# A change to a kernel

A Trainium2 kernel in raw Bass. Each change is traced through the code before it is run; then its result is given, and at the end why.

## The inputs

From the reference program:

~~~python
D_MODEL = 1024
BATCH = 1
SEQ = 512
DEPTH = 2
PLE_DIM = 256
HEAD_DIM = 64
N_Q_HEADS = 16
N_KV_HEADS = 4
Q_PER_KV = N_Q_HEADS // N_KV_HEADS
WINDOW = 128
BLOCK = 128
ROPE_THETA = 10000.0
ATT_Q = N_Q_HEADS * HEAD_DIM
ATT_KV = N_KV_HEADS * HEAD_DIM
RW_HEADS = 16
RW_HEAD = 64
RW_DIM = RW_HEADS * RW_HEAD
DECAY_RANK = 64
ICLR_RANK = 64
GATE_RANK = 160
RW_SHIFT_COLS = 3 * RW_DIM + DECAY_RANK + ICLR_RANK + GATE_RANK
D_IN = ATT_Q + 2 * ATT_KV + RW_SHIFT_COLS + 2 * D_MODEL
FFN_DIM = 2816
CONV_W = 3
NORM_EPS = 1e-6
GN_EPS = 64e-5
GRID_W = 64
CTX_LEN = 256
N_MIXERS = 3
Q_BLOCK = 128
ROPE_BASE = 10000.0
DIFF_DH = 64
DIFF_HEADS = D_MODEL // (2 * DIFF_DH)
GQA_DH = 128
GQA_HEADS = D_MODEL // GQA_DH
GQA_KV_HEADS = max(GQA_HEADS // 4, 1)
GQA_GROUP = GQA_HEADS // GQA_KV_HEADS
GLA_HEADS = 4
GLA_DK = D_MODEL // 2
GLA_DV = D_MODEL
GLA_DK_H = GLA_DK // GLA_HEADS
GLA_DV_H = GLA_DV // GLA_HEADS
GLA_GATE_RANK = 16
GLA_TAU = 16.0
GLA_CHUNK = 64
def setup_inputs(seed=0):
    out = dict(first_inputs(seed))
    for name, value in second_inputs(seed + 1).items():
        if name != "x":
            out[name + "_2"] = value
    return out
def setup_inputs(seed=0):
    import zlib
    import numpy as np
    out = dict(_drawn_inputs(seed))
    spreads = {}
    factors = {'att_sinks': 4.557,
     'rw_gn_b': 5.147,
     'conv_b': 4.876,
     'ctx_2': 3.694,
     'ada_b_2': 8.0,
     'norm1_g_2': 8.0,
     'norm2_g_2': 8.0,
     'diff_q_norm_2': 8.0,
     'diff_k_norm_2': 8.0,
     'diff_lambda_q1_2': 64.0,
     'diff_lambda_k1_2': 64.0,
     'diff_lambda_q2_2': 8.0,
     'diff_lambda_k2_2': 8.0,
     'diff_subln_2': 8.0,
     'gqa_q_norm_2': 8.0,
     'gqa_k_norm_2': 8.0}
    for name, (base, spread) in spreads.items():
        noise = np.random.default_rng([zlib.crc32(name.encode()), seed]).standard_normal(out[name].shape)
        drawn = base * np.exp(spread * noise) if base else spread * noise
        out[name] = jnp.asarray(drawn.astype(out[name].dtype))
    for name, factor in factors.items():
        out[name] = (out[name] * factor).astype(out[name].dtype)
    return out
~~~

## The kernel

This version passes the check below. Parts that the changes do not touch are left out, as marked.

~~~python
import numpy as np
import concourse.bass as bass
import concourse.mybir as mybir
F32 = mybir.dt.float32
F32R = mybir.dt.float32r
I32 = mybir.dt.int32
ALU = mybir.AluOpType
ACT = mybir.ActivationFunctionType
AX_X = mybir.AxisListType.X
P = 128
D = 1024
DT = D // P
S = 512
CTX = 256
T2 = S + CTX
# ... lines 16 to 22 left out
EPS = 1e-6
# ... lines 24 to 27 left out
PIECE = 8
# ... lines 29 to 35 left out
SEG1 = [(0, S)]
# ... lines 37 to 50 left out
for _n, _w in (("ada_b", 96), ("norm1", 16), ("norm2", 16), ("dq", 1), ("dk", 1), ("gq", 1), ("gk", 1),
               ("subln", 1), ("lam", 4), ("cond", 16)):
    COLS2[_n] = _at
    _at += _w
NC2 = _at
CONST = {}
_at = 0
# ... lines 58 to 64 stand in the diff
class Order:
    def __init__(self, names, late):
        self.count, self.n = {}, 0
        for c in range(NCH + 1):
            for name in names.split():
                if (c > 0) if name in late.split() else (c < NCH):
# ... lines 71 to 80 left out
class Sem:
    def __init__(self, nc, name):
        self.h, self.n = nc.alloc_semaphore(name), 0
    def take(self, k):
        base = self.n
        self.n += k
        return base
def go(*programs):
    for p in programs:
        if p is not None:
            for _ in p:
# ... lines 92 to 96 left out
class Prog:
    def __init__(self, nc, a):
        self.nc, self.a = nc, a
        self.T, self.V, self.A, self.G = nc.tensor, nc.vector, nc.scalar, nc.gpsimd
        self.views = {}
        self.ring = nc.alloc_sbuf_tensor("ring", [P, TURN, P], F32)
        self.hi = [nc.alloc_sbuf_tensor(f"whi{i}", [P, PIECE * P], F32R) for i in range(2)]
        self.lo = [nc.alloc_sbuf_tensor(f"wlo{i}", [P, PIECE * P], F32R) for i in range(2)]
# ... lines 105 to 111 stand in the diff
        self.x_spill = nc.dram_tensor("x_spill", [P, DT, S], F32)
        self.m_spill = nc.dram_tensor("m_spill", [P, DT, S], F32)
        self.h_spill = nc.dram_tensor("h_spill", [P, DT, S], F32)
        sem = lambda name: Sem(nc, name)
        self.s_fence = sem("fence")
        self.s_full = [sem(f"w_full{i}") for i in range(SLOTS)]
        self.s_cut_hi, self.s_cut_lo, self.s_mm, self.s_raw = sem("cut_hi"), sem("cut_lo"), sem("mm"), sem("raw")
        self.s_load, self.s_par, self.s_ple_in = sem("load"), sem("load_par"), sem("load_ple")
        self.s_st_x, self.s_ld_x, self.s_st_m, self.s_ld_m = sem("st_x"), sem("ld_x"), sem("st_m"), sem("ld_m")
        self.s_st_h, self.s_ld_h, self.s_out = sem("st_h"), sem("ld_h"), sem("st_out")
        self.s_vq, self.s_gq = sem("dve_seq"), sem("pool_seq")
# ... lines 123 to 129 stand in the diff
            for _ in range(tiles // PIECE):
                p = len(self.kinds)
                self.kinds.append(kind)
                self.cut_of.append(len(self.piece_of) if kind == "cut" else None)
                if kind == "cut":
                    self.piece_of.append(p)
# ... lines 136 to 139 left out
    def view(self, name, at, *shape, dt=F32):
        n = int(np.prod(shape))
        assert at + n <= BIG, (name, at, shape)
        if name in self.views:
            assert self.views[name][1:] == (at, shape), name
        else:
            t = self.nc.alloc_sbuf_tensor_at(name, [P, *shape], dt, offset=self.big_at + 4 * at)
            self.views[name] = (t, at, shape)
        return self.views[name][0]
    def c(self, name, w=128):
        return self.con[:, CONST[name]:CONST[name] + w]
# ... lines 151 to 154 left out
    def vdone(self):
        self.V.wait_ge(self.s_vq.h, self.s_vq.n)
    def vq(self, i):
        i.then_inc(self.s_vq.h, 1)
        self.s_vq.n += 1
# ... lines 160 to 174 left out
    def plan(self, n_steps, width=1):
        base, steps = self.s_mm.take(n_steps), []
        for i in range(n_steps):
            p, at = divmod(self.tile, PIECE)
            k = self.cut_of[p]
            steps.append(Step(p, k, at, width, at == 0, base + i + 1))
            if at + width == PIECE:
                self.cut_end[k] = base + i + 1
# ... lines 183 to 185 left out
    def plan_raw(self, n_steps, width=1):
        base, steps = self.s_raw.take(n_steps), []
# ... lines 188 to 200 left out
    def act_cuts(self, last):
        while self.act_cut <= last:
# ... lines 203 to 209 left out
            self.A.copy(self.hi[k % 2][:], raw).then_inc(self.s_cut_hi.h, 1)
            self.act_cut += 1
    def dve_cuts(self, last):
        while self.dve_cut <= last:
# ... lines 214 to 217 left out
            self.V.tensor_tensor(self.lo[k % 2][:], raw, self.hi[k % 2][:].bitcast(F32),
                                 ALU.subtract).then_inc(self.s_cut_lo.h, 1)
            self.dve_cut += 1
    def halves_of(self, st):
        if st.first:
            self.T.wait_ge(self.s_cut_lo.h, st.cut + 1)
        return self.hi[st.cut % 2][:, st.cols], self.lo[st.cut % 2][:, st.cols]
# ... lines 225 to 238 left out
    def column(self, steps, xh, xl, segs, banks, ready=None):
        T, ps = self.T, self.ps
        kt = len(steps)
        for q, st in enumerate(steps):
            hi, lo = self.halves_of(st)
            if ready:
                ready(q)
            for (c0, cw), b in zip(segs, banks):
                T.matmul(ps[:, b, 0:cw], hi, xh(q, c0, cw), start=q == 0, stop=False, skip_group_check=True)
                T.matmul(ps[:, b, 0:cw], hi, xl(q, c0, cw), start=False, stop=False, skip_group_check=True)
            for (c0, cw), b in zip(segs, banks):
# ... lines 250 to 343 stand in the diff
            for j in range(n):
                if ready:
                    ready(j)
                self.A.copy(hi(j), raw(j)).then_inc(self.s_hhi.h, 1)
            yield
        def dve():
            for j in range(n):
                self.V.wait_ge(self.s_hhi.h, b_hi + j + 1)
                self.V.tensor_tensor(lo(j), raw(j), hi(j).bitcast(F32), ALU.subtract).then_inc(self.s_hlo.h, 1)
# ... lines 353 to 355 left out
    def dense(self, cols, xh, xl, segs, banks_of, free, ready=None, pe_tick=None, act_tick=None,
              dve_tick=None, pool_tick=None):
        first = cols[0][0].cut
        def pe():
            for n, steps in enumerate(cols):
                free(n)
                self.column(steps, xh, xl, segs, banks_of(n), ready if n == 0 else None)
# ... lines 363 to 365 left out
        def act():
            self.act_cuts(min(first + 1, self.ahead(first)))
            for n, steps in enumerate(cols):
# ... lines 369 to 374 left out
        def dve():
            self.dve_cuts(min(first + 1, self.ahead(first)))
            for n, steps in enumerate(cols):
# ... lines 378 to 383 left out
        def pool():
            for n, steps in enumerate(cols):
# ... lines 386 to 393 left out
        sem = lambda name: Sem(self.nc, name)
# ... lines 395 to 416 left out
    def hybrid(self, layer):
        nc, T, V, A, G, ps = self.nc, self.T, self.V, self.A, self.G, self.ps
# ... lines 419 to 426 left out
        A.dma_start(self.x_spill.ap(), self.X[:, :, 0:S]).then_inc(self.s_st_x.h, 16)
# ... lines 428 to 452 left out
    def query_key_value(self, hh, hl, h_hi, h_lo, b_lo):
        T, V, A, G, ps = self.T, self.V, self.A, self.G, self.ps
# ... lines 455 to 465 left out
        dst = lambda n: q_[:, n, :] if n < DT else kk[:, n - DT, :]
# ... lines 467 to 478 left out
        def act_tick(n, value):
# ... lines 480 to 483 left out
            A.copy(raw[n % 2][:], ps[:, n % 4, :]).then_inc(self.s_raw_c.h, 1)
        def turn(n):
# ... lines 486 to 489 left out
            V.tensor_tensor(dst(n), t1[n % 2][:], t2[n % 2][:], ALU.add).then_inc(self.s_roped.h, 1)
# ... lines 491 to 498 left out
        def ready(q):
            T.wait_ge(self.s_nlo.h, b_lo + q + 1)
        go(*self.dense(cols, hh, hl, SEG1, lambda n: [n % 4], free, ready, pe_tick, act_tick, dve_tick, pool_tick))
        def pe():
            rot(n_out - 1)
            T.wait_ge(self.s_raw_c.h, b_raw + n_out)
            for q, st in enumerate(rows):
                hi, lo = self.halves_of(st)
                for tt in range(4):
# ... lines 508 to 510 left out
                    m = T.matmul(ps[:, tt, 0:256], h_lo[:, q, toks], hi, start=False, stop=q == DT - 1,
                                 skip_group_check=True)
                m.then_inc(self.s_mm.h, 1)
            yield
        def act():
# ... lines 516 to 519 left out
            A.copy(vt[:], ps[:, 0:4, 0:256]).then_inc(self.s_vt.h, 1)
# ... lines 521 to 529 left out
    def window_attention(self):
        T, V, A, G, ps, sml = self.T, self.V, self.A, self.G, self.ps, self.sml
# ... lines 532 to 538 left out
        N = len(steps)
# ... lines 540 to 548 left out
        def pe_scores(it):
# ... lines 550 to 553 left out
            for hh in range(4):
# ... lines 555 to 557 left out
                m = T.matmul(o, q_[rows, h // 2, n * P:(n + 1) * P], kdup[rows, g, k0:k0 + kw], start=True, stop=True,
                             skip_group_check=True)
# ... lines 560 to 572 left out
        def pe_values(it):
            n, g = steps[it]
            i, kw, bank = it % 2, width(n), 6 + it % 2
# ... lines 576 to 597 left out
        def act():
# ... lines 599 to 602 left out
            for it in range(N + 1):
                if it < N:
                    n, g = steps[it]
                    i, lo = it % 2, 256 - width(n)
# ... lines 607 to 626 left out
        def dve():
            for it in range(N + 1):
                if it < N:
                    n, g = steps[it]
                    i, kw, lo = it % 2, width(n), 256 - width(n)
                    mx, nm, sm, es = (stat(i, q) for q in range(4))
                    band = self.con[:, CONST["band"] + lo:CONST["band"] + 256].unsqueeze(1).to_broadcast([P, 2, kw])
# ... lines 634 to 664 left out
        def pool():
            for it in range(N):
                n, g = steps[it]
                i, kw, lo = it % 2, width(n), 256 - width(n)
# ... lines 669 to 674 left out
    def gated(self, what, hh, hl, src, hi_at, lo_at, dst, extra=None):
        T, V, A, ps = self.T, self.V, self.A, self.ps
# ... lines 677 to 711 left out
        _, act, dve, _ = self.dense(cols, None, None, SEG1, None, None, act_tick=act_tick, dve_tick=dve_tick)
        go(pe(), act, dve)
    def shifted(self, hh, hl):
        T, V, A, G, ps = self.T, self.V, self.A, self.G, self.ps
# ... lines 716 to 719 left out
        N = 3 + 3 * DT
# ... lines 721 to 741 left out
        def dve_tick(n, value):
            V.wait_ge(self.s_dd.h, b_dd + n + 1)
            dst = low[:, n, :] if n < 3 else rkv[:, n - 3, :]
# ... lines 745 to 753 left out
        at = CONST["sel"] + 14 - 2 * tile
        return self.con[:, at:at + 2 * DT]
    def make_spread(self, spread):
        self.G.tensor_copy(spread, self.c("ident")[0:2 * DT, 0:2 * DT].unsqueeze(2).to_broadcast(
            [2 * DT, 2 * DT, 64])).then_inc(self.s_spr.h, 1)
        return self.s_spr.take(1) + 1
    def recurrence_inputs(self):
        T, V, A, G, ps, sml = self.T, self.V, self.A, self.G, self.ps, self.sml
# ... lines 762 to 781 left out
        def pe_head(j):
            T.wait_ge(self.s_ksq.h, b_ksq + j + 1)
            T.matmul(ps[0:2 * DT, 6, :], self.head_rows(j), f[j][:], start=j == 0, stop=j == DT - 1,
                     skip_group_check=True).then_inc(self.s_ksum.h, 1)
# ... lines 786 to 811 left out
        def act():
# ... lines 813 to 815 left out
            for j, st in enumerate(steps):
# ... lines 817 to 819 left out
                A.activation(BB[:, j, :], ps[:, b0 + 1, :], ACT.Sigmoid,
                             bias=self.p1("a0", j)).then_inc(self.s_ia.h, 1)
# ... lines 822 to 843 left out
                V.tensor_tensor_scan(f[8 + j][:], self.con[:, CONST["segs"]:CONST["segs"] + S], AT[:, j, :], 0.0,
                                     ALU.mult, ALU.add).then_inc(self.s_lc.h, 1)
# ... lines 846 to 888 left out
    def recurrence(self):
# ... lines 890 to 901 left out
        base = [(pe[g], act[g], dve[g], pool[g]) for g in range(2)]
# ... lines 903 to 908 left out
        for _ in range(LAG):
            next(first)
            yield
        for _ in second:
            next(first, None)
            yield
    def scan_pe(self, g, m, ops, base):
        T, ps = self.T, self.ps
        ident = self.c("ident")
# ... lines 918 to 923 left out
        def product(bank, at, wide, *terms):
            for j in range(GP):
                for u in range(2):
                    rows = slice(64 * u, 64 * u + 64)
                    for n, (lt, rh) in enumerate(terms):
                        i = T.matmul(ps[rows, 4 * g + bank, at + j * wide:at + (j + 1) * wide], lt(rows, GP * g + j),
                                     rh(rows, GP * g + j), start=n == 0, stop=n == len(terms) - 1,
                                     skip_group_check=True)
# ... lines 932 to 941 left out
        X, Pw, Y = mat("zz", 0), mat("zz", 1), mat("zz", 2)
# ... lines 943 to 1023 left out
    def scan_act(self, g, m, ops, base):
        A, ps = self.A, self.ps
# ... lines 1026 to 1029 left out
        def one(bank):
# ... lines 1031 to 1033 left out
        for c in range(NCH + 1):
# ... lines 1035 to 1040 left out
            if new:
                pe(c, "tx")
                A.copy(m["zz"][:, mine, 0, :], one(2)).then_inc(sa, 1)
            yield
            if new:
                pe(c, "x2")
                A.wait_ge(self.s_sg2[g].h, base[3] + SCAN_POOL.after(c, "pw"))
                A.copy(m["zz"][:, mine, 0:3:2, :], two(0)).then_inc(sa, 1)
            yield
            if new:
                pe(c, "p2")
                A.copy(m["zz"][:, mine, 0:3:2, :], two(1)).then_inc(sa, 1)
            yield
            if new:
                pe(c, "p3")
                A.copy(m["zz"][:, mine, 2, :], one(0)).then_inc(sa, 1)
            if old:
                pe(c, "yy")
                A.copy(ops[:, mine, (c - 1) * CH:c * CH], one(1)).then_inc(sa, 1)
            yield
            yield
            if new:
                pe(c, "h")
                A.copy(m["hh"][:, mine, :, :], two(3)).then_inc(sa, 1)
            yield
            if new:
                pe(c, "h2")
                A.copy(m["h2"][:, mine, :], one(0)).then_inc(sa, 1)
            yield
            if new:
                pe(c, "tb")
                A.copy(m["bkt"][:, mine, :, :], two(0)).then_inc(sa, 1)
                pe(c, "tv")
                A.copy(m["vt"][:, mine, :], one(2)).then_inc(sa, 1)
    def scan_dve(self, g, m, base):
        V, ps = self.V, self.ps
# ... lines 1077 to 1079 left out
        def pe(c, name):
            V.wait_ge(self.s_sp[g].h, base[0] + SCAN_PE.after(c, name))
        def one(bank):
# ... lines 1083 to 1089 left out
        for c in range(NCH + 1):
# ... lines 1091 to 1099 left out
            if old:
                pe(c, "u")
                V.tensor_copy(m["u"][:, mine, :], one(3)).then_inc(sv, 1)
            yield
            if new:
                pe(c, "p2")
                V.wait_ge(self.s_sg2[g].h, base[3] + SCAN_POOL.after(c, "pw"))
                V.tensor_tensor(Pw, one(2), Pw, ALU.add).then_inc(sv, 1)
            yield
            if new:
                pe(c, "p3")
                V.tensor_tensor(Pw, one(3), Pw, ALU.add).then_inc(sv, 1)
            yield
            if new:
                pe(c, "p4")
                V.tensor_tensor(Pw, one(2), Pw, ALU.add).then_inc(sv, 1)
            if old:
                pe(c, "st")
                V.tensor_tensor(m["st"][:, mine, :], one(0), m["st"][:, mine, :], ALU.add).then_inc(sv, 1)
                V.wait_ge(sv, base[2] + SCAN_DVE.after(c, "st"))
# ... lines 1120 to 1124 left out
            if new:
                pe(c, "q")
                V.tensor_copy(Pw, one(1)).then_inc(sv, 1)
            yield
            if new:
                pe(c, "w1")
                V.tensor_tensor(Pw, one(2), Pw, ALU.add).then_inc(sv, 1)
# ... lines 1132 to 1134 left out
            if new:
                pe(c, "w2")
                V.wait_ge(sv, base[2] + SCAN_DVE.after(c, "w1"))
                V.tensor_tensor(m["pf"][:, mine, :], one(1), Pw, ALU.add).then_inc(sv, 1)
    def scan_pool(self, g, m, base):
        G = self.G
        mine = slice(GP * g, GP * g + GP)
        eye = self.c("eye64", CH).unsqueeze(1).to_broadcast([P, GP, CH])
        for c in range(NCH + 1):
            yield
            yield
            if c < NCH:
                G.wait_ge(self.s_sa[g].h, base[1] + SCAN_ACT.after(c, "tx"))
                G.tensor_tensor(m["zz"][:, mine, 1, :], m["zz"][:, mine, 0, :], eye,
                                ALU.add).then_inc(self.s_sg2[g].h, 1)
            for _ in range(7):
                yield
    def recurrence_out(self):
        T, V, A, G, ps = self.T, self.V, self.A, self.G, self.ps
        (Y, _, _), BON = self.r_k_v(), self.X
# ... lines 1155 to 1162 left out
        b_mean, b_sub, b_sq, b_sum = (s.take(DT) for s in (self.s_ymean, self.s_ysub, self.s_ysq, self.s_ysum))
# ... lines 1164 to 1166 left out
        def pe_head(j):
            T.wait_ge(self.s_ysq.h, b_sq + j + 1)
            T.matmul(ps[0:2 * DT, 6, :], self.head_rows(j), f[j][:], start=j == 0, stop=j == DT - 1,
                     skip_group_check=True).then_inc(self.s_ysum.h, 1)
        def pe():
# ... lines 1172 to 1179 left out
            for j in range(DT):
                if j >= 2:
                    T.wait_ge(self.s_ygate.h, b_gate + j - 1)
                T.matmul(ps[:, 2 + j % 2, :], self.raw_of(steps[2 * j]), low[:, 1, :], start=True, stop=False,
                         skip_group_check=True).then_inc(self.s_raw.h, 1)
                T.matmul(ps[:, 2 + j % 2, :], self.raw_of(steps[2 * j + 1])[0:32, :], low[0:32, 2, :], start=False,
                         stop=True, skip_group_check=True).then_inc(self.s_raw.h, 1)
# ... lines 1187 to 1194 left out
        def act():
            for j in range(DT):
                A.wait_ge(self.s_ysub.h, b_sub + j + 1)
                A.activation(f[j][:], Y[:, j, :], ACT.Square).then_inc(self.s_ysq.h, 1)
            A.wait_ge(self.s_rv1.h, b_rv1 + 1)
            A.activation(rv, rv, ACT.Sqrt).then_inc(self.s_rv2.h, 1)
# ... lines 1201 to 1205 left out
        def dve():
            for j in range(DT):
                V.wait_ge(self.s_ymean.h, b_mean + j + 1)
                V.tensor_tensor(Y[:, j, :], Y[:, j, :], ps[:, j % 2, :], ALU.subtract).then_inc(self.s_ysub.h, 1)
            V.wait_ge(self.s_ysum.h, b_sum + DT)
            V.tensor_scalar(rv, ps[0:2 * DT, 6, :], 1.0 / HD, GN_EPS, ALU.mult, ALU.add).then_inc(self.s_rv1.h, 1)
            V.wait_ge(self.s_rv2.h, b_rv2 + 1)
            V.reciprocal(rv, rv).then_inc(self.s_rv.h, 1)
            for j in range(DT):
# ... lines 1215 to 1217 left out
                V.tensor_scalar(Y[:, j, :], Y[:, j, :], self.p1("gn_w", j), self.p1("gn_b", j), ALU.mult,
                                ALU.add).then_inc(self.s_yaff.h, 1)
# ... lines 1220 to 1223 left out
        def pool():
            for j in range(DT):
                G.wait_ge(self.s_yaff.h, b_aff + j + 1)
                G.tensor_tensor(Y[:, j, :], Y[:, j, :], BON[:, j, 0:S], ALU.add).then_inc(self.s_ybon.h, 1)
# ... lines 1228 to 1230 left out
    def mix_and_project(self):
        T, V, A, G, ps = self.T, self.V, self.A, self.G, self.ps
        H, (Y, _, _) = self.view("h", 6144, DT, S), self.r_k_v()
        MA = self.view("ma", A1 + 4096, DT, S)
        A.dma_start(MA[:], self.m_spill.ap()).then_inc(self.s_ld_m.h, 16)
        A.dma_start(self.X[:, :, 0:S], self.x_spill.ap()).then_inc(self.s_ld_x.h, 16)
        self.s_ld_m.take(16)
        self.s_ld_x.take(16)
# ... lines 1239 to 1241 left out
        mix, Z = self.view("mix", A1 + 12288, DT, S), self.view("z", A1 + 8192, DT, S)
# ... lines 1243 to 1255 left out
            if n >= 4:
                T.wait_ge(self.s_z.h, b_z + n - 3)
        def act_tick(n, value):
            A.wait_ge(self.s_mm.h, value)
            A.copy(Z[:, n, :], ps[:, n % 4, :]).then_inc(self.s_z.h, 1)
        go(*self.dense(cols, lambda q, c0, cw: m_hi[:, q, c0:c0 + cw], lambda q, c0, cw: m_lo[:, q, c0:c0 + cw], SEG1,
# ... lines 1262 to 1274 stand in the diff
        h_lo = self.view("h3_lo", 6144, DT, S, dt=F32R)
        AC, ZF = self.view("ac", A1, FT, S), self.view("zf", A1 + FT * S, DT, S)
        ub = [self.view(f"u{i}", TF + i * 520, 520) for i in range(4)]
        cv = [self.view(f"cv{i}", TF + 2080 + i * S, S) for i in range(4)]
        self.fence()
        for u in ub:
            self.vq(V.memset(u[:, 0:2], 0.0))
# ... lines 1282 to 1287 left out
        def act_tick(n, value):
# ... lines 1289 to 1295 left out
            A.copy(ub[i][:, 2:S + 2], ps[:, n % 4, :]).then_inc(self.s_u.h, 1)
# ... lines 1297 to 1299 left out
        def dve_tick(n, value):
# ... lines 1301 to 1305 left out
            self.vq(V.tensor_scalar(cv[i][:], ub[i][:, 2:S + 2], self.p1("cw", 88 + at), self.p1("cb", at), ALU.mult,
                                    ALU.add))
            self.vdone()
            self.vq(V.scalar_tensor_tensor(cv[i][:], ub[i][:, 1:S + 1], self.p1("cw", 44 + at), cv[i][:], ALU.mult,
                                           ALU.add))
            self.vdone()
            V.scalar_tensor_tensor(cv[i][:], ub[i][:, 0:S], self.p1("cw", at), cv[i][:], ALU.mult,
                                   ALU.add).then_inc(self.s_conv.h, 1)
# ... lines 1314 to 1320 left out
        go(*self.dense(cols, lambda q, c0, cw: h_hi[:, q, c0:c0 + cw], lambda q, c0, cw: h_lo[:, q, c0:c0 + cw], SEG1,
# ... lines 1322 to 1331 left out
        def act_tick(n, value):
            A.wait_ge(self.s_mm.h, value)
            A.copy(ZF[:, n, :], ps[:, n % 4, :]).then_inc(self.s_z.h, 1)
        go(*self.dense(cols, lambda q, c0, cw: a_hi[:, q, c0:c0 + cw], lambda q, c0, cw: a_lo[:, q, c0:c0 + cw], SEG1,
# ... lines 1336 to 1338 left out
        self.ffn_add = self.add_normed(ZF, lambda j: self.p1("fpost", j), 7, TF,
                                       lambda j: A.wait_ge(self.s_z.h, b_z + j + 1))
    def layer_embedding(self, layer):
        T, V, A, G, ps = self.T, self.V, self.A, self.G, self.ps
# ... lines 1343 to 1345 left out
        loaded = self.s_ple_in.take(16) + 16
        A.wait_ge(self.s_ple_in.h, loaded)
        V.wait_ge(self.s_ple_in.h, loaded)
        p_hi = self.view("pe_hi", A1 + 5120, 2, S, dt=F32R)
        p_lo = self.view("pe_lo", A1 + 6144, 2, S, dt=F32R)
        x_hi = self.view("x_hi", A1 + 18560, DT, S, dt=F32R)
# ... lines 1352 to 1358 stand in the diff
        b_gate, b_ple = self.s_pgate.take(DT), self.s_ple.take(DT)
        def pe():
            for n, st in enumerate(cols):
                j, g = divmod(n, 2)
                if j >= 2:
                    T.wait_ge(*((self.s_pgate.h, b_gate + j - 1) if g else (self.s_ple.h, b_ple + j - 1)))
                if g:
                    self.column(st, lambda q, c0, cw: x_hi[:, q, c0:c0 + cw], lambda q, c0, cw: x_lo[:, q, c0:c0 + cw],
                                SEG1, [n % 4], (lambda q: T.wait_ge(self.s_hlo.h, b_xh + q + 1)) if j == 0 else None)
                else:
                    self.column(st, lambda q, c0, cw: p_hi[:, q, c0:c0 + cw], lambda q, c0, cw: p_lo[:, q, c0:c0 + cw],
                                SEG1, [n % 4], (lambda q: T.wait_ge(self.s_hlo.h, b_ph + q + 1)) if j == 0 else None)
# ... lines 1371 to 1383 left out
        _, act, dve, _ = self.dense(cols, None, None, SEG1, None, None, act_tick=act_tick, dve_tick=dve_tick)
# ... lines 1385 to 1390 left out
        sem = lambda name: Sem(self.nc, name)
# ... lines 1392 to 1402 left out
    def second_views(self):
        self.H2 = self.view("hm", 6144, DT, T2)
        self.h2_hi = self.view("hm_hi", A2 + 18432, DT, T2, dt=F32R)
        self.h2_lo = self.view("hm_lo", 6144, DT, T2, dt=F32R)
        self.Q2, self.K2, self.O2 = (self.view(n, A2 + i * 6144, DT, T2) for n, i in (("q2", 0), ("k2", 1), ("o2", 3)))
        self.VTM = self.view("v2", A2 + 2 * 6144, 6, D)
        self.spread2 = self.view("spread2", TB2 + 6144, 2 * DT, 64)[0:2 * DT]
        self.mods = self.sml[:, 100:196].rearrange("p (s c) -> p s c", c=2)
        self.gs = self.sml[:, 196:228]
        self.cond = self.sml[:, 228:244]
        self.lam = self.sml[:, 244:252]
        self.h2h = lambda q, c0, cw: self.h2_hi[:, q, c0:c0 + cw]
        self.h2l = lambda q, c0, cw: self.h2_lo[:, q, c0:c0 + cw]
    def modulation(self, layer):
        T, V, A, ps = self.T, self.V, self.A, self.ps
# ... lines 1418 to 1428 left out
        def pe():
            T.wait_ge(self.s_cond.h, 1)
            for n in range(12):
                if n >= 2:
                    T.wait_ge(self.s_mrow.h, b_row + n - 1)
                for q in range(DT):
                    T.matmul(ps[0:2, n % 2, :], condv[:, q, :], self.raw_of(steps[DT * n + q]), start=q == 0,
                             stop=q == DT - 1, skip_group_check=True).then_inc(self.s_raw.h, 1)
# ... lines 1437 to 1440 left out
        def act():
            for n in range(12):
# ... lines 1443 to 1445 left out
                A.copy(row[n % 2], ps[0:2, n % 2, :]).then_inc(self.s_mrow.h, 1)
# ... lines 1447 to 1466 left out
    def values_token_major(self, width, n_rows):
        T, A, ps = self.T, self.A, self.ps
# ... lines 1469 to 1471 left out
        def pe():
            for r in range(n_rows):
                if r > 0:
                    T.wait_ge(self.s_v2.h, b_v + r)
                for q in range(DT):
                    hi, lo = self.halves_of(steps[r * DT + q])
                    for tt in range(6):
# ... lines 1479 to 1481 left out
                        m = T.matmul(o, self.h2_lo[:, q, toks], hi, start=False, stop=q == DT - 1,
                                     skip_group_check=True)
# ... lines 1484 to 1505 left out
        self.G.tensor_copy(self.spread2, self.c("ident")[0:2 * DT, 0:2 * DT].unsqueeze(2).to_broadcast(
            [2 * DT, 2 * DT, 64])).then_inc(self.s_spr.h, 1)
# ... lines 1508 to 1510 left out
    def project_heads(self, q_segs, n_k, gains, rot, sel, width, ready):
        T, V, A, G, ps, con = self.T, self.V, self.A, self.G, self.ps, self.con
        n_q = DT
        N = n_q + n_k
        e_spr = self.make_spread2()
        segs = lambda n: q_segs if n < n_q else SEG2
        tile = lambda n: self.Q2[:, n, :] if n < n_q else self.K2[:, n - n_q, :]
        gain = lambda n: gains[0] if n < n_q else gains[1]
        wd = lambda n: sum(c for _, c in segs(n))
# ... lines 1520 to 1523 left out
        sq = [self.view(f"hsq{i}", TB2 + i * T2, T2) for i in range(2)]
# ... lines 1525 to 1527 left out
        b_pc, b_sq, b_sum = self.s_pcopy.take(N), self.s_hsq.take(N), self.s_hsum.take(N)
        b_var, b_root, b_rows = self.s_hvar.take(2), self.s_hroot.take(2), self.s_hrows.take(2)
# ... lines 1530 to 1543 left out
        def head_sum(n):
            at = CONST[sel] + 14 - 2 * local(n)
            T.wait_ge(self.s_hsq.h, b_sq + n + 1)
            if n == n_q:
                T.wait_ge(self.s_hvar.h, b_var + 1)
# ... lines 1549 to 1648 left out
        _, act, dve, pool = self.dense(cols, None, None, None, None, None, act_tick=act_tick, dve_tick=dve_tick,
                                       pool_tick=pool_tick)
        go(pe(), act, dve, pool)
    def attention(self, steps, parts, scale, combine, values, out):
        T, V, A, ps, sml = self.T, self.V, self.A, self.ps, self.sml
        N, NP = len(steps), len(parts(steps[0]))
# ... lines 1655 to 1662 left out
        def scores_of(s, q):
            bank = 2 * ((s * NP + q) % 2)
# ... lines 1665 to 1747 left out
    def project_out(self, segs):
        T, V, ps = self.T, self.V, self.ps
        wd = sum(c for _, c in segs)
# ... lines 1751 to 1757 left out
        T, V, ps = self.T, self.V, self.ps
# ... lines 1759 to 1774 left out
    def swiglu(self, segs, b_lo):
        T, V, A, ps = self.T, self.V, self.A, self.ps
        wd = sum(c for _, c in segs)
# ... lines 1778 to 1824 left out
        T, V, A, ps, lam = self.T, self.V, self.A, self.ps, self.lam
# ... lines 1826 to 1862 left out
    def norm_outputs(self):
        T, V, A, ps, con = self.T, self.V, self.A, self.ps, self.con
# ... lines 1865 to 1867 left out
        sq = [self.view(f"hsq{i}", TB2 + i * T2, T2) for i in range(2)]
        b_sq, b_sum, b_spr, b_scl = (s.take(DT) for s in (self.s_hsq, self.s_hsum, self.s_hspr, self.s_scaled))
        b_var, b_root, b_rows = self.s_hvar.take(1), self.s_hroot.take(1), self.s_hrows.take(1)
        def pe():
            T.wait_ge(self.s_spr.h, e_spr)
            for h in range(DT):
                at = CONST["sel_all"] + 14 - 2 * h
                T.wait_ge(self.s_hsq.h, b_sq + h + 1)
# ... lines 1876 to 1888 left out
        def act():
            for h in range(DT):
                if h >= 2:
                    A.wait_ge(self.s_hsum.h, b_sum + h - 1)
                A.activation(sq[h % 2][:], O2[:, h, :], ACT.Square).then_inc(self.s_hsq.h, 1)
            A.wait_ge(self.s_hvar.h, b_var + 1)
            A.activation(rows, rows, ACT.Sqrt).then_inc(self.s_hroot.h, 1)
            yield
        def dve():
# ... lines 1898 to 1901 left out
            V.wait_ge(self.s_hroot.h, b_root + 1)
            V.reciprocal(rows, rows).then_inc(self.s_hrows.h, 1)
# ... lines 1904 to 1912 left out
    def gqa_layer(self):
        T, V = self.T, self.V
# ... lines 1915 to 1917 left out
        self.A.wait_ge(self.s_nhi.h, self.s_nhi.n)
        self.load_tables("tab128")
        self.project_heads(SEG1, 2, (self.p2("gq"), self.p2("gk")), self.c("rot_ax128"), "sel_all", 128,
                           lambda q: T.wait_ge(self.s_nlo.h, b_lo + q + 1))
# ... lines 1922 to 1932 left out
    def start(self):
        T, V, A, G, con, tab = self.T, self.V, self.A, self.G, self.con, self.tab
        self.X = self.view("x", 0, DT, T2)
        A.dma_start(con[:], self.a["con"]).then_inc(self.s_load.h, 16)
        A.dma_start(tab[:].bitcast(I32)[:, 0, :], self.a["pos"]).then_inc(self.s_load.h, 16)
        A.dma_start(self.X[:, :, 0:S], self.a["x"]).then_inc(self.s_load.h, 16)
        A.dma_start(self.X[:, :, S:T2], self.a["ctx"]).then_inc(self.s_load.h, 16)
# ... lines 1940 to 1951 left out
        self.vq(V.tensor_scalar(ang, ang, con[:, CONST["invf"]:CONST["invf"] + 1], None, ALU.mult))
        for n, (which, shift) in enumerate(((1, 0.0), (0, 0.25))):
# ... lines 1954 to 1970 left out
    def whole(self):
        T, V, A, G = self.T, self.V, self.A, self.G
# ... lines 1973 to 1988 left out
        A.dma_start(self.a["out"], self.X[:, :, 0:S]).then_inc(self.s_out.h, 16)
# ... lines 1990 to 1992 left out
def key_segments(s0, s1):
    out = []
    for c0, cw, b in ((0, S, 0), (S, CTX, 1)):
        lo, hi = max(s0, c0), min(s1, c0 + cw)
# ... lines 1997 to 2007 left out
    return np.concatenate(cols, axis=1).reshape(-1, P, P)
# ... lines 2009 to 2012 left out
def _constants():
    con = np.zeros((P, NCONST), np.float32)
    def put(name, m):
        con[:, CONST[name]:CONST[name] + m.shape[1]] = m
    eye = np.eye(P, dtype=np.float32)
    blk = np.kron(np.eye(2), np.ones((64, 64)))
    put("ident", eye)
    put("ones_d", np.full((P, P), 1.0 / D))
    put("ones_128", np.full((P, P), 1.0 / P))
    put("blk", blk)
    put("blk_64", blk / 64)
# ... lines 2024 to 2031 left out
    put("rot_nx", rot(P, 64, 32))
    put("rot_ax64", rot(P, 32, 16))
    put("rot_ax128", rot(P, 64, 32))
# ... lines 2035 to 2037 left out
    put("m_ba", two(np.concatenate([s <= t, (s < t) & same], axis=1)))
    put("m_ka", two(np.concatenate([s <= t, s < t], axis=1)))
    put("m_offT", two((s < t) & ~same))
    put("eye64", two(s == t))
    seg = np.ones((P, S))
    seg[:, ::CH] = 0
    put("segs", seg)
    q, kk = np.meshgrid(np.arange(P), np.arange(2 * P), indexing="ij")
    dist = q + P - kk
    put("band", np.where((dist >= 0) & (dist < P), 0.0, NEG))
    half = HD // 2
    inv = np.power(np.float32(10000.0), -np.arange(half, dtype=np.float32) / half)
    sel = np.zeros((P, 30))
    sel[:64, 14] = 1
    sel[64:, 15] = 1
    put("sel", sel)
# ... lines 2054 to 2059 stand in the diff
    half = dh // 2
    inv = np.float32(10000.0) ** (-np.arange(0, half, 2, dtype=np.float32) / np.float32(half))
    pos = np.arange(S)
    r = (pos // 64).astype(np.float32)[:, None] * inv[None]
    c = (pos % 64).astype(np.float32)[:, None] * inv[None]
    ang = np.concatenate([r, r, c, c], axis=-1).astype(np.float32)
    n = P // dh
    return np.stack([np.tile(np.cos(ang).T, (n, 1)), np.tile(np.sin(ang).T, (n, 1))], axis=1).astype(np.float32)
def layout(i):
    f = {n: np.asarray(v) for n, v in i.items()}
    ws = []
    for l in range(L):
        w = f["w_in"][l]
        c = np.cumsum([0, 1024, 256, 256, 3072, 64, 64, 160, 1024, 1024])
        q, kk, v, rkv, wd, ad, gd, ga, gb = (w[:, c[n]:c[n + 1]] for n in range(9))
        ws += [_tiles(q), _tiles(kk), _rows(v, 2), _inter(ga, f["w_o_att"][l])]
        low = np.concatenate([wd, ad, gd, _zeros(D, 96)], axis=1)
# ... lines 2077 to 2095 left out
    assert n == sum(tiles for tiles, _ in STREAM)
# ... lines 2097 to 2154 left out
~~~

## The check

Each version is built for the chip and then run in the instruction-level simulator with its race detector on. The run must end, and the outputs must be finite and agree with the reference within bounds. A version can fail by a data race, a semaphore race, a deadlock, NaN or inf, wrong values, a read of memory that it has not written, or a refusal by the build. The simulator fills memory that was never written with NaN and refuses most reads of bytes that still belong to an earlier tile. The race detector takes semaphore waits and drains, with what follows from them, as order. Queue order serves between TensorE's matmuls and transposes, except in the row-tile case below; on another engine it does not order a compute instruction's write after an earlier compute instruction's read, whatever the distance. It also counts as data races, when nothing orders them, two engines on one PSUM bank and 32-partition quadrant, reads included; two matmuls from different row tiles of one tiling mode into one bank and quadrant; and two Pool instructions in which different Q7 cores both read or both write the same 16 partitions, the cores being counted from each operand's start partition. A wait on an engine's compute instruction covers its earlier compute instructions. Most reads of SBUF or PSUM bytes last written under another tensor's name are refused, padding included.

## Change 1, to the kernel above

~~~diff
--- before.py
+++ after.py
@@ -58,7 +58,7 @@
 for _n, _w in (("ident", 128), ("ones_d", 128), ("ones_128", 128), ("blk", 128), ("blk_64", 128),
                ("rot_nx", 128), ("rot_ax64", 128), ("rot_ax128", 128), ("m_ba", 128), ("m_offT", 64),
                ("m_ka", 128), ("eye64", 64), ("segs", 512),
-               ("band", 256), ("invf", 1), ("sel", 30), ("sel_all", 30)):
+               ("band", 256), ("invf", 1), ("sel", 30), ("sel_all", 30), ("eps", 1)):
     CONST[_n] = _at
     _at += _w
 NCONST = _at
@@ -105,7 +105,8 @@
         self.con = nc.alloc_sbuf_tensor("con", [P, NCONST], F32)
         self.tab = nc.alloc_sbuf_tensor("tab", [P, 2, S], F32)
         self.par = nc.alloc_sbuf_tensor("par", [P, max(NC1, NC2)], F32)
-        self.sml = nc.alloc_sbuf_tensor("sml", [P, 640], F32)
+        self.sml = nc.alloc_sbuf_tensor("sml", [P, 320], F32)
+        self.inv = nc.alloc_sbuf_tensor("inv", [P, T2 // 4], F32)
         self.big = nc.alloc_sbuf_tensor("big", [P, BIG], F32)
         self.big_at = nc.lookup_mloc(self.big).addr
         self.ps = nc.alloc_psum_tensor("ps", [P, 8, 512], F32)
@@ -123,7 +124,7 @@
         self.s_sq, self.s_sqm, self.s_var, self.s_root = sem("sq"), sem("sq_mm"), sem("var"), sem("root")
         self.s_rsq = sem("rsq")
         self.s_normed, self.s_nhi, self.s_nlo, self.s_xadd = sem("normed"), sem("n_hi"), sem("n_lo"), sem("x_add")
-        self.s_zn = sem("z_normed")
+        self.s_zn, self.s_xadv = sem("z_normed"), sem("x_add_dve")
         self.s_hhi, self.s_hlo = sem("half_hi"), sem("half_lo")
         self.kinds, self.cut_of, self.piece_of = [], [], []
         for tiles, kind in STREAM:
@@ -250,94 +251,116 @@
                 m = T.matmul(ps[:, b, 0:cw], lo, xh(q, c0, cw), start=False, stop=q == kt - 1,
                              skip_group_check=True)
             m.then_inc(self.s_mm.h, 1)
-    def stats_pe(self, b_sq, n, segs, banks, ones, sq):
+    def stats_pe(self, b_sq, b_root, n, wd, banks, sq):
+        T, ps, w = self.T, self.ps, wd // 4
         for j in range(n):
-            self.T.wait_ge(self.s_sq.h, b_sq + j + 1)
-            for (c0, cw), b in zip(segs, banks):
-                m = self.T.matmul(self.ps[:, b, 0:cw], ones, sq(j % 2)[:, c0:c0 + cw], start=j == 0, stop=j == n - 1,
-                                  skip_group_check=True)
+            T.wait_ge(self.s_sq.h, b_sq + j + 1)
+            for g in range(4):
+                m = T.matmul(ps[32 * g:32 * g + 32, banks[0], 0:w], self.c("ones_d", 32), sq(j % 2)[:, g * w:(g + 1) * w],
+                             start=j == 0, stop=j == n - 1, skip_group_check=True)
             m.then_inc(self.s_sqm.h, 1)
-    def stats_act(self, b_sqm, b_var, n, src, sq, rs, ready=None):
+        T.wait_ge(self.s_root.h, b_root + 1)
+        for g in range(4):
+            one = CONST["ident"] + 32 * g
+            pick = self.con[:, one:one + 1].to_broadcast([P, P])
+            for c0 in range(g * w, (g + 1) * w, 64):
+                m = T.matmul(ps[:, banks[c0 // S], c0 % S:c0 % S + 64], pick,
+                             self.inv[:, c0 - g * w:c0 - g * w + 64], start=True, stop=True, skip_group_check=True)
+        m.then_inc(self.s_rsq.h, 1)
+    def stats_act(self, b_sqm, n, wd, bank, src, sq, ready=None):
+        A, w = self.A, wd // 4
+        A.activation(self.sml[:, 300:301], self.c("eps", 1), ACT.Sqrt)
         for j in range(n):
             if ready:
                 ready(j)
             if j >= 2:
-                self.A.wait_ge(self.s_sqm.h, b_sqm + j - 1)
-            self.A.activation(sq(j % 2), src(j), ACT.Square).then_inc(self.s_sq.h, 1)
-        self.A.wait_ge(self.s_var.h, b_var + 1)
-        self.A.activation(rs, rs, ACT.Sqrt).then_inc(self.s_root.h, 1)
-    def stats_dve(self, b_sqm, b_root, n, segs, banks, rs):
-        self.V.wait_ge(self.s_sqm.h, b_sqm + n)
-        for (c0, cw), b in zip(segs, banks):
-            i = self.V.tensor_scalar(rs[:, c0:c0 + cw], self.ps[:, b, 0:cw], EPS, None, ALU.add)
-        i.then_inc(self.s_var.h, 1)
-        self.V.wait_ge(self.s_root.h, b_root + 1)
-        self.V.reciprocal(rs, rs).then_inc(self.s_rsq.h, 1)
+                A.wait_ge(self.s_sqm.h, b_sqm + j - 1)
+            A.activation(sq(j % 2), src(j), ACT.Square).then_inc(self.s_sq.h, 1)
+        A.wait_ge(self.s_sqm.h, b_sqm + n)
+        A.activation(self.inv[:, 0:w], self.ps[:, bank, 0:w], ACT.Sqrt, bias=self.c("eps", 1)).then_inc(self.s_var.h, 1)
+    def stats_dve(self, b_var, wd):
+        self.V.wait_ge(self.s_var.h, b_var + 1)
+        self.V.reciprocal(self.inv[:, 0:wd // 4], self.inv[:, 0:wd // 4]).then_inc(self.s_root.h, 1)
     def norm_to(self, dst, segs, gain, banks, tmp_at, hi, lo, shift=None, ready=None):
-        A, V = self.A, self.V
+        A, V, ps = self.A, self.V, self.ps
         wd = sum(c for _, c in segs)
         sqs = [self.view(f"n_sq{tmp_at}_{wd}_{i}", tmp_at + i * wd, wd) for i in range(2)]
-        rs = self.view(f"n_rs{tmp_at}_{wd}", tmp_at + 2 * wd, wd)[:]
         sq = lambda i: sqs[i][:]
-        b_sq, b_sqm, b_var = self.s_sq.take(DT), self.s_sqm.take(DT), self.s_var.take(1)
-        b_root, b_rsq = self.s_root.take(1), self.s_rsq.take(1)
+        b_sq, b_sqm, b_rsq = self.s_sq.take(DT), self.s_sqm.take(DT), self.s_rsq.take(1)
+        b_var, b_root = self.s_var.take(1), self.s_root.take(1)
         b_norm, b_hi, b_lo = self.s_normed.take(DT), self.s_nhi.take(DT), self.s_nlo.take(DT)
         def pe():
-            self.stats_pe(b_sq, DT, segs, banks, self.c("ones_d"), sq)
+            self.stats_pe(b_sq, b_root, DT, wd, banks, sq)
             yield
         def act():
-            self.stats_act(b_sqm, b_var, DT, lambda j: self.X[:, j, 0:wd], sq, rs, ready)
+            self.stats_act(b_sqm, DT, wd, banks[0], lambda j: self.X[:, j, 0:wd], sq, ready)
             for j in range(DT):
                 A.wait_ge(self.s_normed.h, b_norm + j + 1)
-                A.copy(hi[:, j, 0:wd], dst[:, j, 0:wd]).then_inc(self.s_nhi.h, 1)
-            yield
+                if shift is None:
+                    i = A.copy(hi[:, j, 0:wd], dst[:, j, 0:wd])
+                else:
+                    for si, (c0, cw) in enumerate(segs):
+                        i = A.activation(hi[:, j, c0:c0 + cw], dst[:, j, c0:c0 + cw], ACT.Identity, bias=shift(j, si))
+                i.then_inc(self.s_nhi.h, 1)
+            yield
+        def lower(j):
+            V.wait_ge(self.s_nhi.h, b_hi + j + 1)
+            if shift is None:
+                i = V.tensor_tensor(lo[:, j, 0:wd], dst[:, j, 0:wd], hi[:, j, 0:wd].bitcast(F32), ALU.subtract)
+            else:
+                for si, (c0, cw) in enumerate(segs):
+                    i = V.scalar_tensor_tensor(lo[:, j, c0:c0 + cw], dst[:, j, c0:c0 + cw], shift(j, si),
+                                               hi[:, j, c0:c0 + cw].bitcast(F32), ALU.add, ALU.subtract)
+            i.then_inc(self.s_nlo.h, 1)
         def dve():
-            self.stats_dve(b_sqm, b_root, DT, segs, banks, rs)
+            self.stats_dve(b_var, wd)
             V.wait_ge(self.s_rsq.h, b_rsq + 1)
             for j in range(DT):
                 for si, (c0, cw) in enumerate(segs):
                     i = V.scalar_tensor_tensor(dst[:, j, c0:c0 + cw], self.X[:, j, c0:c0 + cw], gain(j, si),
-                                               rs[:, c0:c0 + cw], ALU.mult, ALU.mult)
-                    if shift is not None:
-                        self.vq(i)
-                        self.vdone()
-                        i = V.tensor_scalar(dst[:, j, c0:c0 + cw], dst[:, j, c0:c0 + cw], shift(j, si), None, ALU.add)
+                                               ps[:, banks[si], 0:cw], ALU.mult, ALU.mult)
                 i.then_inc(self.s_normed.h, 1)
-            for j in range(DT):
-                V.wait_ge(self.s_nhi.h, b_hi + j + 1)
-                V.tensor_tensor(lo[:, j, 0:wd], dst[:, j, 0:wd], hi[:, j, 0:wd].bitcast(F32),
-                                ALU.subtract).then_inc(self.s_nlo.h, 1)
+                if j >= 1:
+                    lower(j - 1)
+            lower(DT - 1)
             yield
         go(pe(), act(), dve())
         return b_lo
     def add_normed(self, Z, gain, bank, tmp_at, ready=None):
-        V, G = self.V, self.G
+        V, G, ps = self.V, self.G, self.ps
         sqs = [self.view(f"z_sq{tmp_at}_{i}", tmp_at + i * S, S) for i in range(2)]
-        rs = self.view(f"z_rs{tmp_at}", tmp_at + 2 * S, S)[:]
         sq = lambda i: sqs[i][:]
-        b_sq, b_sqm, b_var = self.s_sq.take(DT), self.s_sqm.take(DT), self.s_var.take(1)
-        b_root, b_rsq = self.s_root.take(1), self.s_rsq.take(1)
-        b_zn, b_add = self.s_zn.take(DT), self.s_xadd.take(DT)
+        b_sq, b_sqm, b_rsq = self.s_sq.take(DT), self.s_sqm.take(DT), self.s_rsq.take(1)
+        b_var, b_root = self.s_var.take(1), self.s_root.take(1)
+        b_zn, b_add, b_adv = self.s_zn.take(DT), self.s_xadd.take(DT // 2), self.s_xadv.take(DT // 2)
         def pe():
-            self.stats_pe(b_sq, DT, SEG1, [bank], self.c("ones_d"), sq)
+            self.stats_pe(b_sq, b_root, DT, S, [bank], sq)
             yield
         def act():
-            self.stats_act(b_sqm, b_var, DT, lambda j: Z[:, j, :], sq, rs, ready)
+            self.stats_act(b_sqm, DT, S, bank, lambda j: Z[:, j, :], sq, ready)
             yield
         def dve():
-            self.stats_dve(b_sqm, b_root, DT, SEG1, [bank], rs)
+            self.stats_dve(b_var, S)
             V.wait_ge(self.s_rsq.h, b_rsq + 1)
-            for j in range(DT):
-                V.scalar_tensor_tensor(Z[:, j, :], Z[:, j, :], gain(j), rs, ALU.mult,
-                                       ALU.mult).then_inc(self.s_zn.h, 1)
+            for j in range(0, DT, 2):
+                for i in (j + 1, j):
+                    V.scalar_tensor_tensor(Z[:, i, :], Z[:, i, :], gain(i), ps[:, bank, :], ALU.mult,
+                                           ALU.mult).then_inc(self.s_zn.h, 1)
+                V.wait_ge(self.s_zn.h, b_zn + j + 2)
+                V.tensor_tensor(self.X[:, j, 0:S], self.X[:, j, 0:S], Z[:, j, :], ALU.add).then_inc(self.s_xadv.h, 1)
             yield
         def pool():
-            for j in range(DT):
-                G.wait_ge(self.s_zn.h, b_zn + j + 1)
+            for j in range(1, DT, 2):
+                G.wait_ge(self.s_zn.h, b_zn + j)
                 G.tensor_tensor(self.X[:, j, 0:S], self.X[:, j, 0:S], Z[:, j, :], ALU.add).then_inc(self.s_xadd.h, 1)
             yield
         go(pe(), act(), dve(), pool())
-        return b_add
+        return b_add, b_adv
+    def x_added(self, eng, base, j):
+        if j % 2:
+            eng.wait_ge(self.s_xadd.h, base[0] + j // 2 + 1)
+        else:
+            eng.wait_ge(self.s_xadv.h, base[1] + j // 2 + 1)
     def halves(self, n, raw, hi, lo, ready=None):
         b_hi, b_lo = self.s_hhi.take(n), self.s_hlo.take(n)
         def act():
@@ -1262,13 +1285,14 @@
                        lambda n: [n % 4], free, lambda q: T.wait_ge(self.s_hlo.h, b_half + q + 1), act_tick=act_tick))
         V.wait_ge(self.s_z.h, b_z + DT)
         G.wait_ge(self.s_ld_x.h, self.s_ld_x.n)
+        V.wait_ge(self.s_ld_x.h, self.s_ld_x.n)
         b_add = self.add_normed(Z, lambda j: self.p1("post", j), 7, TMP,
                                 lambda j: A.wait_ge(self.s_z.h, b_z + j + 1))
         h_hi = self.view("h3_hi", A1 + 19488, DT, S, dt=F32R)
         h_lo = self.view("h3_lo", 6144, DT, S, dt=F32R)
-        V.wait_ge(self.s_xadd.h, b_add + DT)
+        self.x_added(V, b_add, DT - 1)
         self.norm_to(H, SEG1, lambda j, si: self.p1("fpre", j), [6], A1 + 24000, h_hi, h_lo,
-                     ready=lambda j: A.wait_ge(self.s_xadd.h, b_add + j + 1))
+                     ready=lambda j: self.x_added(A, b_add, j))
     def conv_ffn(self):
         T, V, A, G, ps = self.T, self.V, self.A, self.G, self.ps
         h_hi = self.view("h3_hi", A1 + 19488, DT, S, dt=F32R)
@@ -1352,7 +1376,7 @@
         x_lo = self.view("x_lo", A1 + 22656, DT, S, dt=F32R)
         b_ph = self.halves(2, lambda j: PE_[:, j, :], lambda j: p_hi[:, j, :], lambda j: p_lo[:, j, :])
         b_xh = self.halves(DT, lambda j: self.X[:, j, 0:S], lambda j: x_hi[:, j, :], lambda j: x_lo[:, j, :],
-                           lambda j: A.wait_ge(self.s_xadd.h, self.ffn_add + j + 1))
+                           lambda j: self.x_added(A, self.ffn_add, j))
         gt = [self.view(f"pgt{i}", TF + i * S, S) for i in range(2)]
         steps = self.plan(10 * DT)
         cols = [c for n in range(DT) for c in (steps[10 * n:10 * n + 2], steps[10 * n + 2:10 * n + 10])]
@@ -2054,6 +2078,7 @@
     sel_all = np.zeros((P, 30))
     sel_all[:, 14:16] = 1
     put("sel_all", sel_all)
+    put("eps", np.full((P, 1), EPS))
     put("invf", np.tile(inv, 4)[:, None])
     return con
 def _axial(dh):
~~~

### Trace

1. The hunks, in order.
   - `CONST` gains `("eps", 1)`; the last hunk fills it with `put("eps", ...)`.
   - `sml` goes from 640 to 320 columns; `inv` [128, 192] is new.
   - `s_xadv` is a new semaphore.
   - `stats_pe` makes 32-partition statistics in `banks[0]`, then spreads `inv` into `banks` and increments `s_rsq`.
   - `stats_act` gains a dummy Sqrt into `sml[:, 300:301]`, then takes the square root from PSUM into `inv`.
   - `stats_dve` takes the reciprocal of `inv`.
   - `norm_to` reads the scale from PSUM, moves the shift into hi and lo, and interleaves `lower`.
   - `add_normed` splits the X additions between DVE (even j) and Pool (odd j); `x_added` waits for either.
   - `mix_and_project` and `layer_embedding` use `x_added`; DVE gains a wait on `s_ld_x`.

2. Space. Per partition, `con` grows by 4 bytes, `sml` shrinks by 1280 and `inv` adds 768, so the total falls. The printed views of `sml` end at column 252, and the dummy writes column 300. Columns used by the attention statistics and recurrence are on left-out lines.

3. Statistics, wd = 512. `w` is 128. At each j, four matmuls use `self.c("ones_d", 32)`, M = 32, and write partitions 32g to 32g+31, columns 0:128. Does the `start` of g = 1 clear the group of g = 0? The Trainium skill's PSUM page puts the zero region at the bank times the quadrants written, so the four groups are independent. All use the same full row span and different column tiles, and 96 is a legal column start. At j = 7 each quadrant g holds the means of tokens 128g to 128g+127 on all its 32 rows.

4. The statistics chain. ACT waits `b_sqm + n`, reads `ps[:, bank, 0:w]` on all 128 partitions with the `eps` bias, writes `inv[:, 0:w]` and increments `s_var`. DVE waits it, inverts in place and increments `s_root`. PE waits `b_root + 1` before writing the bank again. ACT's read is therefore ordered before PE's write. Every `inv` element that PE reads was written under that name.

5. The spread. `pick` is column 32g of the identity broadcast with step 0, so lhsT[k, m] is 1 only at k = 32g and the output is `inv[32g, n]` on all 128 rows. Other rows contribute zero times a finite value. For S, g = 0 writes columns 0 and 64, and g = 3 writes 384 and 448. For T2, `w` is 192: g = 0 starts at 0, 64, 128; g = 2 at 384, 448, 512, the last being `banks[1]` column 0; g = 3 ends at 704, `banks[1]` columns 192:256. No chunk crosses 512. Each `start=True` clears bits only, and nothing accumulates afterwards, so earlier chunks keep their data. The moving columns stay within 0:192.

6. Does the single `s_rsq` increment cover all chunks? It hangs on the last matmul, and a wait on it covers the earlier ones. DVE waits `b_rsq + 1` before reading PSUM. Each scaling has one PSUM tensor input, which is legal.

7. Reuse of `inv`. The next call's ACT write follows a wait on new `s_sqm` values, raised by PE after the old spread. No overlap remains. The dummy write of column 300 repeats, but between two calls ACT waits for matmuls that consumed its later Squares, which covers the earlier dummy.

8. Who loads `eps` before ACT reads it? `con` is loaded on `s_load`, the same semaphore as X and ctx. ACT's first Square reads X, so a sound wait must cover all those DMAs; the wait line itself is left out.

9. Longer PSUM reads. Formerly DVE left the bank before the root; now it reads it through the eighth normed tile. `lower(0)` follows normed 1, so PE may begin consuming lo tile 0 while normed 2 to 7 still read the bank. Does a consumer use that bank? The printed calls use bank 6 followed by dense banks `n % 4`, and `add_normed` uses 7 with the embedding on 0 to 3. No clash there. Banks of the other `norm_to` calls are on left-out lines. For a later statistic in bank 6, ACT has waited every `s_normed`, and its next Square gates PE.

10. `norm_to` order. DVE issues normed 0, normed 1, lower 0, ..., normed 7, lower 6, lower 7. ACT's copy j needs normed j only, and `lower(j-1)` needs copy j-1, so no cycle forms. `hm_lo` shares offset 6144 and shape with `hm`: lower(j-1) replaces exactly tile j-1, whose ACT read is covered by the `s_nhi` wait. Normed j touches another tile. Bytes read as `dst` were last written as `dst`.

11. The shift. hi becomes rounded dst + shift and lo becomes (dst + shift) - hi, summing to the same value as before. ACT now reads the shift columns; it has waited `s_normed` from DVE, which formerly read those columns itself, so their writers precede through DVE's earlier waits. The unshifted `dst` is then overwritten by lo in the printed second-half layout. The per-segment increments sit on the last segment and cover the first.

12. `add_normed`. DVE writes Z in the order 1, 0, 3, 2, 5, 4, 7, 6. Pool at j = 1 waits `b_zn + 1`, at j = 3 `b_zn + 3`, at j = 7 `b_zn + 7`: the first, third and seventh increments are exactly those tiles. DVE adds tile 0 after `b_zn + 2` and tile 6 after `b_zn + 8`. Could the even DVE add read X before its reload? The added `V.wait_ge(self.s_ld_x.h, ...)` orders that. DVE and Pool touch disjoint tiles.

13. `x_added`. j = 1 waits `base[0] + 1`, j = 7 `base[0] + 4`; j = 0 waits `base[1] + 1`, j = 6 `base[1] + 4`, matching takes of 4 and 4. In the following norm DVE rereads its own even X tiles: its wait on `s_var` follows ACT's sqrt, and ACT had waited `s_xadv` for each, so completion is established. `layer_embedding` reads X only after the same ACT waits, and its DVE subtraction follows `s_hhi`. In the second addition, Pool's writes follow `s_zn`, after the preceding norm's reads of X.

14. Weighing. The riskiest new access is DVE's prolonged read of the norm bank while PE may begin the next projection. On the printed calls, banks 6 and 7 against `n % 4` close it; the unprinted bank choices and `sml` columns are the remaining doubt. Nothing printed leads to a failure, so a pass is forecast.

Verdict before the run: it passes the check (chance of passing: 77 in 100).

### Result

The version passed the check. It also gave the right result on a Trainium2 chip.

## Why change 1 passed

A near version failed with a data race:

~~~text
RaceCondition: Single-core race (core 0)
READ(x_49) without proper synchronization with prior op WRITE(x_49) that updates ld_x to 16, but this READ only waited on ld_x >= 0. The prior op is SDMA packets on HWDGE queue of Activation (qActDynamicHW) engines 0,1,2,3,4,5,6,7,8,9,10,11,12,13,14,15 (#10 on engine 0).
Prior Instruction I-8751 : ACT DMACopy out=[dt.float32@x_49_set:[[6144, 128], [768, 8], [1, 512]]] in=[dt.float32@x_spill_set:[[512, 1024], [1, 1], [1, 512]]] queue=qActDynamicHW mode=Copy oob_is_err=True cce_op=AluOpType.bypass single_packet=False ant_dge_precooked=False  update:S[ld_x]+=16
[cut]
~~~

From that version to this one:

~~~diff
--- before.py
+++ after.py
@@ -1286,4 +1286,5 @@
         V.wait_ge(self.s_z.h, b_z + DT)
         G.wait_ge(self.s_ld_x.h, self.s_ld_x.n)
+        V.wait_ge(self.s_ld_x.h, self.s_ld_x.n)
         b_add = self.add_normed(Z, lambda j: self.p1("post", j), 7, TMP,
                                 lambda j: A.wait_ge(self.s_z.h, b_z + j + 1))
~~~

The place most easily broken is the first addition to X after its reload. `mix_and_project` issues `A.dma_start(self.X[:, :, 0:S], self.x_spill.ap()).then_inc(self.s_ld_x.h, 16)`. Before the change only Pool did the addition, and `G.wait_ge(self.s_ld_x.h, self.s_ld_x.n)` stood in front of it. DVE met X only later, behind waits on `s_xadd`.

The change gives the even tiles to DVE: `V.tensor_tensor(self.X[:, j, 0:S], self.X[:, j, 0:S], Z[:, j, :], ALU.add)`. Its own waits are for `s_z`, `s_var`, `s_rsq` and `s_zn`. None of these follows from the reload, and Pool's wait orders nothing for DVE. The added `V.wait_ge(self.s_ld_x.h, self.s_ld_x.n)` does.

The near version differs by that one line. Its message names the transfer from `x_spill` into `x_49`, which updates `ld_x` to 16, and a read that "only waited on ld_x >= 0". The reader's instruction is cut; it is likely DVE's even-tile addition.

The deciding rule comes from the message: a read must be ordered after the transfer that fills its operand, here by a wait on the transfer's semaphore, the engine's own or one that its other waits follow from. The Trainium skill's DMA page agrees that only the full count of 16 means all data has landed.

Elsewhere Pool and DVE hold disjoint X tiles, and the `s_root` wait orders ACT's bank read before PE's spread.

The trace in hindsight. The forecast was right. Step 12 decided it: it asked whether the even DVE addition could read X before its reload and closed that with the added wait, the very line the near version lacks. The closing step ranked the prolonged read of the norm bank as riskier; that read passed the race detector too.

Recounted: increments 1, 3 and 7 of the order 1, 0, 3, 2, 5, 4, 7, 6 are tiles 1, 3 and 7; the last T2 chunk, 704, falls at columns 192:256 of `banks[1]`.

Steps 2, 8, 9 and 11 rested partly on left-out lines: `sml` columns, the load wait, other banks and the shift's writers. The pass settles these for the simulator, and the chip run gave the right result.

To carry over. When part of an update moves from one engine to another, check that the new engine has its own ordering after every DMA that fills the operand, since the old engine's wait does not carry over.
